# A change to a kernel

A Trainium2 kernel in raw Bass. Each change is traced through the code before it is run; then its result is given, and at the end why.

## The inputs

From the reference program:

~~~python
D_MODEL = 2048
BATCH = 1
SEQ = 256
DEPTH = 1
MEM_LEN = 256
MLA_HEADS = 8
MLA_NOPE_DIM = 128
MLA_ROPE_DIM = 64
MLA_QK_DIM = MLA_NOPE_DIM + MLA_ROPE_DIM
MLA_V_DIM = 128
MLA_Q_RANK = 512
MLA_KV_RANK = 256
SB_HEADS = 8
SB_HEAD_DIM = 128
MLA_OUT = MLA_HEADS * MLA_V_DIM
SB_OUT = SB_HEADS * SB_HEAD_DIM
D_MIX = MLA_OUT + SB_OUT
IN_SPLITS = (MLA_Q_RANK,
             MLA_Q_RANK + MLA_KV_RANK,
             MLA_Q_RANK + MLA_KV_RANK + MLA_ROPE_DIM,
             MLA_Q_RANK + MLA_KV_RANK + MLA_ROPE_DIM + SB_OUT,
             MLA_Q_RANK + MLA_KV_RANK + MLA_ROPE_DIM + 2 * SB_OUT)
IN_COLS = MLA_Q_RANK + MLA_KV_RANK + MLA_ROPE_DIM + 3 * SB_OUT
MEM_HEADS = 4
MEM_HEAD_DIM = 128
N_GROUPS = 4
EXPERTS_PER_GROUP = 8
N_EXPERTS = N_GROUPS * EXPERTS_PER_GROUP
TOP_K = 2
D_EXPERT = 512
Q_BLOCK = 128
ROPE_THETA = 10000.0
EPS = 1e-6
kernel_name = "hymba_mla_stickbreaking_hiermoe_block"
~~~

The reference program's inputs, by name, type and shape:

~~~text
x: float32 [1, 256, 2048]
mem: float32 [1, 256, 2048]
positions: int32 [1, 256]
norm_mix: float32 [1, 2048]
w_in: float32 [1, 2048, 3904]
norm_q_lat: float32 [1, 512]
w_q_b: float32 [1, 512, 1536]
norm_kv_lat: float32 [1, 256]
w_kv_b: float32 [1, 256, 2048]
norm_mla_out: float32 [1, 1024]
norm_sb_out: float32 [1, 1024]
w_out: float32 [1, 2048, 2048]
norm_mem_x: float32 [1, 2048]
norm_mem_src: float32 [1, 2048]
w_mem_q: float32 [1, 2048, 512]
w_mem_kv: float32 [1, 2048, 1024]
w_mem_o: float32 [1, 512, 2048]
norm_ffn: float32 [1, 2048]
w_group: float32 [1, 2048, 4]
b_group: float32 [1, 4]
w_expert_router: float32 [1, 2048, 32]
b_expert: float32 [1, 32]
w_gate: float32 [1, 32, 2048, 512]
w_up: float32 [1, 32, 2048, 512]
w_down: float32 [1, 32, 512, 2048]
norm_final: float32 [2048]
~~~

## The kernel

This version passes the check below. Parts that the changes do not touch are left out, as marked.

~~~python
from contextlib import ExitStack
import concourse.bass as bass
from concourse import mybir
F32 = mybir.dt.float32
F32R = mybir.dt.float32r
I32 = mybir.dt.int32
U32 = mybir.dt.uint32
ALU = mybir.AluOpType
ACT = mybir.ActivationFunctionType
AX = mybir.AxisListType.X
P = 128
SEQ, D = 256, 2048
TT = SEQ // P
KD = D // P
Q_RANK, KV_RANK, ROPE = 512, 256, 64
HEADS, HD = 8, 128
# ... lines 17 to 25 left out
EPS = 1e-6
SC_MLA = float(HD + ROPE) ** -0.5
SC_SB = float(HD) ** -0.5
BLK = 3 * P
# ... lines 30 to 35 stand in the diff
Q_LAT, KV_LAT, SB_Q, SB_K, SB_V, Q_PE, Q_NOPE, K_NOPE, V_MLA = 0, 1, 2, 4, 6, 8, 9, 11, 13
MEM_K, MEM_V, W_OUT, MEM_Q, MEM_O, CHUNKS = 15, 16, 17, 25, 26, 30
def chunk_tiles(c):
    if Q_PE <= c < K_NOPE:
        return Q_RANK // P
    if K_NOPE <= c < MEM_K:
        return KV_RANK // P
    if W_OUT <= c < MEM_Q:
        return HEADS
    return MEM_HEADS if c >= MEM_O else KD
def chunk_cols(c):
    return KV_RANK + ROPE if c == KV_LAT else UN
UNITS = []
for _c in range(CHUNKS):
    if _c == W_OUT:
        UNITS += [(_c + g, i) for i0, i1 in ((0, 3), (3, 4)) for g in range(2) for i in range(i0, i1)]
    elif _c != W_OUT + 1:
        UNITS += [(_c, i) for i in range(chunk_tiles(_c) // UK)]
POS = {unit: n for n, unit in enumerate(UNITS)}
START = [POS[(c, 0)] for c in range(CHUNKS)]
# ... lines 56 to 62 stand in the diff
SPLITS = [("mix", KD), ("q", 4), ("kv", 2), ("mem", KD), ("out", KD), ("memx", KD), ("memo", MEM_HEADS)]
SPLIT0 = {}
_n = 0
for _name, _k in SPLITS:
# ... lines 67 to 76 left out
def layer(nc, x, mem, positions, norm_mix, w_in, norm_q_lat, w_q_b, norm_kv_lat, w_kv_b,
# ... lines 78 to 82 left out
    def S(name):
        if name not in sems:
            sems[name] = ctx.enter_context(nc.semaphore(name))
        return sems[name]
    with ctx:
        base = nc.sbuf_base + (-nc.sbuf_base) % 64
        at = [base]
        limit = nc.sbuf_usable_end
        def place(name, shape, dt=F32, offset=None):
            size = 4
            for s in shape[1:]:
                size *= s
            if offset is None:
                offset = at[0]
                at[0] += size + (-size) % 64
            assert offset + size <= limit, (name, offset + size, limit)
            return nc.alloc_sbuf_tensor_at(name, shape, dt, offset=offset)
        x_res = place("x_res", [P, TT, D])
        a_hi_at = at[0]
        a_hi = place("a_hi", [P, KD, SEQ], F32R)
        a_lo_at = at[0]
        a_lo = place("a_lo", [P, KD, SEQ], F32R)
        w_at = at[0]
        w_raw = place("w_raw", [P, RING, UK, UN])
# ... lines 107 to 112 stand in the diff
        ones = place("ones", [P, P])
        above_at = at[0]
        above = place("above", [P, P])
        sb_mask = place("sb_mask", [P, BLK])
        mla_mask_at = at[0]
        mla_mask = place("mla_mask", [P, BLK])
        before = sb_mask[:, 0:P]
        g_nat_at = at[0]
# ... lines 121 to 123 left out
        sums = place("sums", [P, 16])
        rstd = place("rstd", [P, 16])
# ... lines 126 to 136 left out
        e_at = at[0]
        qsb_t = place("qsb_t", [P, HEADS, SEQ])
        ksb_t = place("ksb_t", [P, HEADS, SEQ])
        v_sb = place("v_sb", [P, TT, HEADS * HD])
        q_t = place("q_t", [P, HEADS, SEQ])
        qpe_t = place("qpe_t", [P, HEADS // 2, SEQ])
        k_at = at[0]
        k_t = place("k_t", [P, HEADS, SEQ])
        kpe_t = place("kpe_t", [P, SEQ])
        v_mla = place("v_mla", [P, TT, HEADS * HD])
        o_at = at[0]
# ... lines 148 to 153 stand in the diff
        ckv_hi = place("ckv_hi", [P, 2, SEQ], F32R, offset=at[0])
        ckv_lo = place("ckv_lo", [P, 2, SEQ], F32R, offset=at[0] + 2048)
        gu = [place("gu0", [P, 2, 2, KD // 2, FE], offset=e_at),
              place("gu1", [P, 2, 2, KD // 2, FE], offset=w_at)]
        down0 = place("down0", [P, 2, D], offset=e_at + 4 * 16 * 1024)
        down1 = place("down1", [P, 2, D], offset=a_lo_at)
        a2_hi = place("a2_hi", [P, KD, SEQ], F32R, offset=e_at)
        a2_lo = place("a2_lo", [P, KD, SEQ], F32R, offset=e_at + 16 * 1024)
        at[0] -= (Q_RANK + KV_RANK + ROPE) * TT * 4
        p_mla = place("p_mla", [P, 2, BLK])
        pt_mla = place("pt_mla", [P, BLK])
        sb_e = place("sb_e", [P, BLK])
# ... lines 166 to 172 stand in the diff
        row_r = place("row_r", [P, HEADS, TT])
        pm = place("pm", [P, 2, TT, SEQ], offset=a_hi_at)
        pmt = place("pmt", [P, 2, TT, SEQ], offset=a_hi_at + 4096)
        mrow = place("mrow", [P, 4, MEM_HEADS, TT], offset=a_hi_at + 8192)
        o_mem = place("o_mem", [P, TT, UN], offset=w_at + 48 * 1024)
        memo_lo = place("memo_lo", [P, MEM_HEADS, SEQ], F32R, offset=w_at + 52 * 1024)
        h_t = place("h_t", [P, 2, 4, SEQ], offset=a_hi_at + 4096)
        junk1 = place("junk1", [P, UN], offset=e_at + 40 * 1024)
        junk2 = place("junk2", [P, UN], offset=a_hi_at + 12 * 1024)
# ... lines 182 to 187 left out
        x_slots = place("x_slots", [P, UN], offset=end_at + 2048)
        y_sb = place("y_sb", [P, UN], offset=end_at + 4096)
# ... lines 190 to 196 left out
        g_fin = place("g_fin", [P, D], offset=e_at)
        squares = place("squares", [P, UN], offset=w_at)
        squares_v = place("squares_v", [P, UN], offset=w_at + 2048)
        x_gain = place("x_gain", [P, BY_GAIN, UN], offset=w_at + 4096)
        comb_t, act_t = turned_6[:, 0:TT, :], turned_6[:, TT, :]
        h_nat = place("h_nat", [P, TT, KD, P], offset=a_hi_at)
        ps = [ctx.enter_context(nc.psum_tensor(f"ps{i}", [P, 512], F32)) for i in range(8)]
        def unit_src(c, i):
            rows = slice(i * UK * P, (i + 1) * UK * P)
            def cols(w, n0, n=UN):
                return w[0, rows, n0:n0 + n].rearrange("(k p) n -> p k n", p=P)
# ... lines 208 to 210 left out
            if MEM_K <= c <= MEM_V:
                return [cols(w_mem_kv, (c - MEM_K) * UN)]
            if c < Q_PE:
                n0 = {Q_LAT: 0, KV_LAT: Q_RANK}.get(c, Q_RANK + KV_RANK + ROPE + (c - SB_Q) * UN)
                return [cols(w_in, n0, chunk_cols(c))]
            if c == Q_PE:
                return [headed(w_q_b, HD + ROPE, 0, HEADS, HD, HD + ROPE)]
            if c < K_NOPE:
                return [headed(w_q_b, HD + ROPE, 4 * (c - Q_NOPE), 4, 0, HD)]
            if c < V_MLA:
                return [headed(w_kv_b, 2 * HD, 4 * (c - K_NOPE), 4, 0, HD)]
            if c < W_OUT:
                return [headed(w_kv_b, 2 * HD, 4 * (c - V_MLA), 4, HD, 2 * HD)]
            if c < MEM_Q:
                q, g = divmod(c - W_OUT, 2)
                rows = slice((g * HEADS + i * UK) * P, (g * HEADS + (i + 1) * UK) * P)
                return [w_out[0, rows, q * UN:(q + 1) * UN].rearrange("(k p) n -> p k n", p=P)]
            if c == MEM_Q:
                return [cols(w_mem_q, 0)]
            return [cols(w_mem_o, (c - MEM_O) * UN)]
# ... lines 231 to 234 left out
        def turned_dst(c):
            if c == MEM_K:
                return km_t[:, :, :]
            if c in (SB_Q, SB_Q + 1):
                return qsb_t[:, 4 * (c - SB_Q):4 * (c - SB_Q) + 4, :]
# ... lines 240 to 249 left out
        bank0 = {}
# ... lines 251 to 266 left out
        SS_MEM, SS_X, SS_Q, SS_KV, SS_A, SS_B, SS_X1, SS_X2, = range(0, 16, 2)
        block = ctx.enter_context(nc.Block())
        @block.sync
        def _(sp):
# ... lines 271 to 281 left out
            for u, (c, i) in enumerate(UNITS):
# ... lines 283 to 288 left out
                if u >= RING:
                    sp.wait_ge(S("w_split"), u - RING + 1)
                dst = w_raw[:, u % RING, :, 0:chunk_cols(c)]
                (src,) = unit_src(c, i)
                if len(src.shape) == 4:
                    for k in range(UK):
                        sp.dma_start(dst[:, k, :].rearrange("p (h c) -> p h c", h=src.shape[2]),
                                     src[:, k]).then_inc(S(f"w_loaded{u % RING}"), 16)
                else:
                    sp.dma_start(dst, src).then_inc(S(f"w_loaded{u % RING}"), 16)
# ... lines 299 to 317 left out
            sp.wait_ge(S("w_used"), START[MEM_O])
# ... lines 319 to 360 left out
        def _(pe):
# ... lines 362 to 375 left out
            def out_turn(n):
                p, b = OUT_PAIRS[n], SPLIT0["out"] // 2 + n
                pe.wait_ge(S("o_copied"), 2 * (p % 4) + 2)
                if n < 6:
                    pe.wait_ge(S("split_lo"), 2 * bank_before(b) + 2)
                for i in range(2):
                    for t in range(TT):
                        k = 2 * p + i
                        mm = pe.transpose(ps[SPLIT_BANK[b]][:, i * SEQ + t * P:i * SEQ + (t + 1) * P],
                                          o_cat[:, t, k * P:(k + 1) * P], ident[:, :])
                mm.then_inc(S("split_turned"), 1)
# ... lines 387 to 407 left out
            def turn(c):
                j = TURNED.index(c)
                if c in (KV_LAT, Q_PE):
                    pe.wait_ge(S("roped"), 1 if c == KV_LAT else 2)
                else:
                    pe.wait_ge(*chunk_out(c))
                for b in range(1 if c == KV_LAT else 2):
                    m = bank0[c] + b
                    bank = ps[turn_bank(m)]
                    if m >= 4:
                        pe.wait_ge(S("turn_copied"), turn_free(m))
                    for i in range(1 if c == KV_LAT else 2):
                        for t in range(TT):
                            f = 2 * b + i
                            mm = pe.transpose(bank[:, i * SEQ + t * P:i * SEQ + (t + 1) * P],
                                              nat[:, j % 2, t, f * P:(f + 1) * P], ident[:, :])
                    mm.then_inc(S("turned"), 1)
# ... lines 425 to 440 left out
            for c in range(KV_LAT, Q_PE):
# ... lines 442 to 444 left out
                if c == SB_K + 1:
                    pe.wait_ge(S("turn_copied"), bank0[SB_K])
# ... lines 447 to 451 left out
                if SB_Q <= c - 1 < SB_V:
                    turn(c - 1)
                if c == SB_K:
                    pe.wait_ge(S("turn_copied"), bank0[SB_Q + 1])
                    split_turn("q", c_q)
            turn(KV_LAT)
            pe.wait_ge(S("turn_copied"), bank0[KV_LAT])
            pe.wait_ge(S("mem_loaded"), 16)
            for n, (c, i) in enumerate(LATENT):
# ... lines 461 to 464 left out
                if n < KD // 2:
                    split_turn("mem", mem_sb, 2 * n, 2 * n + 2)
                if c == Q_NOPE + 1:
                    turn((Q_PE, Q_NOPE)[i])
                if K_NOPE <= c <= V_MLA:
                    turn(c - 1)
            def scores(h):
                s, z = ps[0], ps[1]
                if h == 0:
                    pe.wait_ge(*chunk_out(V_MLA + 1))
# ... lines 475 to 480 stand in the diff
                    o = s[:, 0:P] if t == 0 else s[:, P:BLK]
                    q = slice(t * P, (t + 1) * P)
                    pe.matmul(o, q_t[:, h, q], k_t[:, h, 0:n], start=True, stop=False)
# ... lines 484 to 492 stand in the diff
                project_units(c, [i], HEADS * (c - W_OUT))
            def turn_probs(h):
                pe.wait_ge(S("mla_probs"), h + 1)
# ... lines 496 to 501 left out
            def later(h):
                pe.wait_ge(S("sb_masked"), h + 1)
                if h >= 1:
                    pe.wait_ge(S("sb_summed"), h)
                m = sb_m
                pe.matmul(ps[5][:, 0:SEQ], above[:, :], m[:, 0:SEQ], start=True, stop=False)
                pe.matmul(ps[5][:, P:SEQ], ones[:, :], m[:, SEQ:BLK], start=False, stop=True)
                pe.matmul(ps[5][:, SEQ:BLK], above[:, :], m[:, SEQ:BLK], start=True,
                          stop=True).then_inc(S("sb_later"), 1)
            def values(h):
                o = ps[6]
                if h >= 1:
# ... lines 514 to 520 stand in the diff
                    pe.matmul(o[:, (2 * m + 1) * P:(2 * m + 2) * P], w[:, P:SEQ], v[:, 0, d],
                              start=True, stop=False)
                    mm = pe.matmul(o[:, (2 * m + 1) * P:(2 * m + 2) * P], w[:, SEQ:BLK],
                                   v[:, 1, d], start=False, stop=True)
                mm.then_inc(S("o_made"), 1)
            pe.wait_ge(S("split_lo"), SPLIT0["mem"] + 2)
            project_units(MEM_K, [0])
            pe.wait_ge(S("turn_copied"), bank0[MEM_K])
            scores(0)
# ... lines 530 to 551 stand in the diff
                values(h)
            project_out(W_OUT, 2)
            pe.wait_ge(S("probs_copied"), HEADS)
            pe.wait_ge(S("sb_summed"), HEADS)
            out_turn(6)
            out_turn(7)
            for i in range(3):
# ... lines 559 to 567 stand in the diff
            project_units(MEM_Q, range(0, 3), 0, a2_hi, a2_lo)
            pe.wait_ge(*chunk_out(MEM_Q - 1))
            split_turn("memx", x_res, KD - 4, KD)
# ... lines 571 to 577 stand in the diff
                for t in range(TT):
                    mm = pe.matmul(ps[h][:, t * SEQ:(t + 1) * SEQ], qm_t[:, h, t * P:(t + 1) * P],
                                   km_t[:, h, :], start=True, stop=True)
                mm.then_inc(S("mem_scores"), 1)
# ... lines 582 to 598 left out
            pe.wait_ge(*chunk_out(MEM_Q - 1))
# ... lines 600 to 772 left out
        def _(sc):
            done = [0]
            def rounded(upto):
                for u in range(done[0], min(upto, len(UNITS))):
                    c, i = UNITS[u]
                    n = chunk_cols(c)
                    per = sum(16 * (UK if len(unit_src(*UNITS[v])[0].shape) == 4 else 1)
                              for v in range(u % RING, u + 1, RING))
                    sc.wait_ge(S(f"w_loaded{u % RING}"), per)
                    if u >= RING:
                        sc.wait_ge(S("w_used"), u - RING + 1)
                    sc.activation(w_hi[:, u % RING, :, 0:n], w_raw[:, u % RING, :, 0:n],
                                  ACT.Copy).then_inc(S("w_rounded"), 1)
                done[0] = max(done[0], upto)
            def square(src, acc, junk):
                sc.activation(junk, src, ACT.Square, accum_out=acc).then_inc(S("squared"), 1)
            sq = [0]
            def squares_of(src, col, junk):
                for t in range(TT):
                    square(src[:, t], sums[:, col + t:col + t + 1], junk)
                    sq[0] += 1
                    sc.wait_ge(S("squared"), sq[0])
# ... lines 795 to 805 left out
            def out_head(n):
                p, b = OUT_PAIRS[n], SPLIT0["out"] // 2 + n
                sc.wait_ge(S("w_used"), POS[(MEM_V, p)] + 1)
                sc.wait_ge(S("split_turned"), b + 1)
                for i in range(2):
                    k = 2 * p + i
                    sc.activation(a_hi[:, k, :], ps[SPLIT_BANK[b]][:, i * SEQ:(i + 1) * SEQ], ACT.Copy,
                                  scale=g_t[:, 54 + k:55 + k]).then_inc(S("split_hi"), 1)
            def chunk_copy(c, dst, col=None):
                sc.wait_ge(S("w_used"), DONE[c])
                for t in range(TT):
                    ins = sc.activation(dst(t), ps[acc_bank(c) + t][:, 0:chunk_cols(c)], ACT.Copy,
                                        scale=rstd[:, col + t:col + t + 1])
                ins.then_inc(S("chunk_copied"), 1)
            def to_nat(c, col):
                j = TURNED.index(c)
                if j >= 2:
                    sc.wait_ge(S("turned"), bank0[TURNED[j - 1]])
                chunk_copy(c, lambda t: nat[:, j % 2, t, :], col)
            def x_squares(q, chunk_junk):
                for t in range(TT):
                    if xsq[0]:
                        sc.wait_ge(S("x_squared"), xsq[0])
                    sc.activation(chunk_junk[:, :], x_res[:, t, q * UN:(q + 1) * UN], ACT.Square,
# ... lines 830 to 838 left out
            for kk in range(KD // 2):
                split_head("mix", 0, k_from=2 * kk, k_to=2 * kk + 2)
                rounded(kk + 1)
# ... lines 842 to 844 left out
            junk = v_mla[:, :, :].rearrange("p t d -> p (t d)")
            for t in range(TT):
                rounded(START[KV_LAT] + 2 * t + 2)
                square(x_res[:, t], sums[:, SS_X + t:SS_X + t + 1], junk)
                sq[0] += 1
                sc.wait_ge(S("squared"), sq[0])
            rounded(DONE[Q_LAT] + RING)
            sc.wait_ge(S("rstd"), 1)
            for c in range(Q_LAT, Q_PE):
                rounded(DONE[c] + RING)
                if c == Q_LAT:
                    chunk_copy(c, lambda t: c_q[:, t, :], SS_X)
                    sc.wait_ge(*chunk_out(c))
                    squares_of(c_q, SS_Q, junk[:, 0:Q_RANK])
                elif c == KV_LAT:
                    chunk_copy(c, lambda t: c_kv[:, t, :], SS_X)
                    sc.wait_ge(*chunk_out(c))
                    squares_of(c_kv[:, :, 0:KV_RANK], SS_KV, junk[:, 0:KV_RANK])
                    sc.dma_start(mem_sb[:, :, :], mem[0].rearrange("(t p) d -> p t d", p=P)).then_inc(
# ... lines 864 to 871 left out
                else:
                    n0 = (c - SB_V) * UN
                    chunk_copy(c, lambda t: v_sb[:, t, n0:n0 + UN], SS_X)
# ... lines 875 to 878 left out
            sc.wait_ge(S("rstd"), 3)
            for n, (c, i) in enumerate(LATENT):
                rounded(POS[(c, i)] + RING)
                if n < KD // 2:
                    split_head("mem", 16, START[Q_PE], k_from=2 * n, k_to=2 * n + 2)
                if POS[(c, i)] + 1 < DONE[c]:
# ... lines 885 to 895 stand in the diff
                    for g in range(2):
                        d = (g * HEADS + h) * HD
                        if steps[0]:
                            sc.wait_ge(S("head_squared"), steps[0])
                        sc.activation(head_junk[:, :], o_cat[:, t, d:d + HD], ACT.Square,
                                      accum_out=head_ss[:, t, g, h:h + 1]).then_inc(
# ... lines 902 to 908 stand in the diff
                    h = i - 1
                    sc.wait_ge(S("probs_turned"), h + 1)
                    if h >= 1:
                        sc.wait_ge(S("o_made"), h)
                    sc.activation(pt_mla[:, :], ps[4][:, 0:BLK], ACT.Copy).then_inc(
# ... lines 914 to 919 stand in the diff
                    sc.activation(sb_e[:, :], ps[1][:, 0:BLK], ACT.Abs).then_inc(S("sb_abs"), 1)
                    sc.wait_ge(S("sb_abs"), h + 1)
                    sc.activation(sb_e[:, :], sb_e[:, :], ACT.Exp, scale=-SC_SB).then_inc(
                        S("sb_expabs"), 1)
                    sc.wait_ge(S("sb_expabs"), h + 1)
                    if h >= 1:
                        sc.wait_ge(S("sb_logs"), h)
                    sc.activation(sb_l[:, :], sb_e[:, :], ACT.Ln, bias=1.0).then_inc(
                        S("sb_log1p"), 1)
                    sc.wait_ge(S("mla_max"), h + 1)
                    for t, cols in enumerate((slice(0, P), slice(P, BLK))):
                        ins = sc.activation(p_mla[:, h % 2, cols], p_mla[:, h % 2, cols], ACT.Exp,
                                            bias=row_n[:, h, t:t + 1],
# ... lines 933 to 949 stand in the diff
            rounded(POS[(W_OUT + 1, 0)] + RING)
            out_head(6)
            out_head(7)
            def memx_heads(q):
                split_head("memx", 32, hi=a2_hi, k_from=4 * q, k_to=4 * q + 4)
                x_squares(q, junk1)
            for c in range(W_OUT, MEM_Q):
# ... lines 957 to 966 stand in the diff
                    h = i
                    sc.wait_ge(S("mem_max"), h + 1)
                    if h >= 2:
                        sc.wait_ge(S("mem_pturned"), h - 1)
                    for t in range(TT):
                        ins = sc.activation(pm[:, h % 2, t, :], ps[h][:, t * SEQ:(t + 1) * SEQ],
                                            ACT.Exp, bias=mrow[:, 1, h, t:t + 1], scale=SC_SB,
# ... lines 974 to 983 left out
            split_head("memo", None, START[MEM_O])
            for q in range(4):
# ... lines 986 to 988 left out
                rounded(DONE[MEM_O + q] + RING)
# ... lines 990 to 996 left out
            sc.wait_ge(S("rstd"), 7)
            sc.wait_ge(S("w_used"), len(UNITS))
            sc.wait_ge(S("logits"), 4)
            for t in range(TT):
                sc.activation(h_nat[:, t], x_res[:, t, :].rearrange("q (p k) -> q k p", k=KD), ACT.Copy,
                              scale=rstd[:, SS_X2 + t:SS_X2 + t + 1]).then_inc(S(f"h_ready{t}"), 1)
# ... lines 1003 to 1057 left out
            for g in range(BY_GAIN):
                sc.wait_ge(S("gain_applied"), g + 1)
                sc.activation(x_res[:, 1, g * UN:(g + 1) * UN], x_gain[:, g, :], ACT.Copy,
                              scale=rstd[:, 1:2]).then_inc(S("final_scaled"), 1)
        @block.vector
        def _(ve):
            done = [0]
            steps = [0]
            def link(ins):
                steps[0] += 1
                ins.then_inc(S("vector_step"), 1)
                ve.wait_ge(S("vector_step"), steps[0])
            def split_w(upto):
                for u in range(done[0], min(upto, len(UNITS))):
                    n = chunk_cols(UNITS[u][0])
                    ve.wait_ge(S("w_rounded"), u + 1)
                    ve.tensor_tensor(w_lo[:, u % RING, :, 0:n], w_raw[:, u % RING, :, 0:n],
                                     w_hi[:, u % RING, :, 0:n], ALU.subtract).then_inc(
                                         S("w_split"), 1)
                done[0] = max(done[0], upto)
            def split_rest(name, g0, a0=0, hi=a_hi, lo=a_lo, k_from=0, k_to=None):
                k0, kn = SPLIT0[name], SPLIT_K[name]
                for k in range(k_from, kn if k_to is None else k_to):
                    b, i = (k0 + k) // 2, k % 2
                    ve.wait_ge(S("split_hi"), k0 + k - i + 2)
                    ve.scalar_tensor_tensor(
                        out=lo[:, a0 + k, :], in0=ps[SPLIT_BANK[b]][:, i * SEQ:(i + 1) * SEQ],
                        scalar=1.0 if g0 is None else g_t[:, g0 + k:g0 + k + 1],
                        in1=hi[:, a0 + k, :], op0=ALU.mult, op1=ALU.subtract).then_inc(
                            S("split_lo"), 1)
            def out_rest(n):
                p, b = OUT_PAIRS[n], SPLIT0["out"] // 2 + n
                ve.wait_ge(S("split_hi"), 2 * b + 2)
                for i in range(2):
                    k = 2 * p + i
                    ve.scalar_tensor_tensor(
                        out=a_lo[:, k, :], in0=ps[SPLIT_BANK[b]][:, i * SEQ:(i + 1) * SEQ],
                        scalar=g_t[:, 54 + k:55 + k], in1=a_hi[:, k, :], op0=ALU.mult,
                        op1=ALU.subtract).then_inc(S("split_lo"), 1)
            def copy_turned(c):
                dst = None if c == KV_LAT else turned_dst(c)
                for b in range(1 if c == KV_LAT else 2):
                    m = bank0[c] + b
                    ve.wait_ge(S("turned"), m + 1)
                    if c == KV_LAT:
                        ve.tensor_copy(kpe_t[:, :], ps[turn_bank(m)][:, 0:SEQ]).then_inc(
                            S("turn_copied"), 1)
                    else:
                        ve.tensor_copy(dst[:, 2 * b:2 * b + 2, :].rearrange("p h t -> p (h t)"),
                                       ps[turn_bank(m)][:, :]).then_inc(S("turn_copied"), 1)
# ... lines 1108 to 1129 left out
            split_w(DONE[Q_LAT] + RING)
# ... lines 1131 to 1147 left out
            link(ve.tensor_scalar(turns[:, :, :], ang, 1.0 / (2 * pi), magic, ALU.mult, ALU.add))
            link(ve.tensor_scalar(turns[:, :, :], turns[:, :, :], -magic, None, ALU.add))
            for cc in (c1, c2, c3):
                link(ve.scalar_tensor_tensor(out=ang, in0=turns[:, :, :], scalar=-cc, in1=ang,
                                             op0=ALU.mult, op1=ALU.add))
            link(ve.tensor_scalar(cosv, ang, pi / 2, None, ALU.add))
            link(ve.tensor_scalar(turns[:, :, :], cosv, pi, -2 * pi, ALU.is_gt, ALU.mult))
            link(ve.tensor_tensor(cosv, cosv, turns[:, :, :], ALU.add))
            ve.tensor_scalar(rope_cs[:, :, :, :], rope_cs[:, :, :, :], 3.1415925, -3.1415925, ALU.min,
                             ALU.max).then_inc(S("angles"), 1)
            for c in range(Q_LAT, Q_PE):
                split_w(DONE[c] + RING)
                if c == SB_K + 1:
                    split_rest("kv", 52, hi=ckv_hi, lo=ckv_lo)
                if SB_Q <= c - 1 < SB_V:
                    copy_turned(c - 1)
                    if c == SB_K:
                        split_rest("q", 48, hi=cq_hi, lo=cq_lo)
                    if c - 1 == SB_K + 1:
                        j = TURNED.index(KV_LAT)
                        ve.wait_ge(S("rope_ready"), 1)
                        ve.wait_ge(S("turned"), bank0[SB_K + 1])
# ... lines 1170 to 1176 left out
            copy_turned(KV_LAT)
            for n, (c, i) in enumerate(LATENT):
                split_w(POS[(c, i)] + RING)
# ... lines 1180 to 1188 left out
                if c == Q_NOPE + 1:
                    copy_turned((Q_PE, Q_NOPE)[i])
                if K_NOPE <= c <= V_MLA:
                    copy_turned(c - 1)
            ve.wait_ge(S("w_used"), START[MEM_K])
            for i in range(HEADS + 1):
                split_w(START[MEM_K] + 2 * i + RING)
                if i >= 1:
                    h = i - 1
# ... lines 1198 to 1205 stand in the diff
                    ve.scalar_tensor_tensor(out=p_mla[:, h % 2], in0=ps[0][:, 0:BLK], scalar=SC_MLA,
                                            in1=mla_mask[:, :], op0=ALU.mult, op1=ALU.add).then_inc(
                                                S("mla_masked"), 1)
                    ve.wait_ge(S("mla_masked"), h + 1)
                    ve.tensor_reduce(row_m[:, h, 0:1], p_mla[:, h % 2, 0:P], AX, ALU.max)
# ... lines 1211 to 1236 stand in the diff
                    link(ve.reciprocal(row_r[:, h, :], row_s[:, h, :]))
                    o = ps[6]
                    for t in range(TT):
# ... lines 1240 to 1244 left out
            split_w(POS[(W_OUT + 1, 0)] + RING)
            out_rest(6)
            out_rest(7)
            ve.wait_ge(S("head_squared"), 4 * HEADS)
            for g, col in enumerate((SS_A, SS_B)):
                ins = ve.tensor_reduce(sums[:, col:col + TT].rearrange("p (t a) -> p t a", a=1),
                                       head_ss[:, :, g, :], AX, ALU.add)
            ins.then_inc(S("sums_made"), 1)
            def add_chunk(c, n0):
                ve.wait_ge(S("w_used"), DONE[c])
                for t in range(TT):
                    xs = x_res[:, t, n0:n0 + UN]
                    ins = ve.tensor_tensor(xs, ps[acc_bank(c) + t][:, :], xs, ALU.add)
                ins.then_inc(S("chunk_added"), 1)
            def add_heads(c):
                q, g = divmod(c - W_OUT, 2)
                col = (SS_A, SS_B)[g]
                ve.wait_ge(S("w_used"), DONE[c])
                for t in range(TT):
                    xs = x_res[:, t, q * UN:(q + 1) * UN]
                    if g:
                        ve.wait_ge(S("half_added"), 2 * q + t + 1)
                    ins = ve.scalar_tensor_tensor(out=xs, in0=ps[acc_bank(c) + t][:, :],
                                                  scalar=rstd[:, col + t:col + t + 1], in1=xs,
                                                  op0=ALU.mult, op1=ALU.add)
# ... lines 1270 to 1276 left out
            def x_sums(col, squares_):
                ve.wait_ge(S("x_squared"), squares_)
                ve.tensor_reduce(sums[:, col:col + TT].rearrange("p (t a) -> p t a", a=1),
                                 chunk_ss[:, :, :], AX, ALU.add).then_inc(S("sums_made"), 1)
            def memx_rests(q):
# ... lines 1282 to 1297 stand in the diff
                    "p (t m) -> p t m", t=TT), AX, ALU.max))
                ve.tensor_scalar(mrow[:, 1, i, :], mrow[:, 0, i, :], -SC_SB, None, ALU.mult).then_inc(
                    S("mem_max"), 1)
# ... lines 1301 to 1318 left out
            for q in range(4):
                if q >= 1:
                    router_copy(q - 1)
                add_chunk(MEM_O + q, q * UN)
                split_w(DONE[MEM_O + q] + RING)
# ... lines 1324 to 1352 left out
            ve.wait_ge(S("rstd"), 7)
            ve.wait_ge(S("logits"), 4)
            ve.wait_ge(S("router_consts"), 3)
            for t in range(TT):
                ins = ve.scalar_tensor_tensor(out=lg[:, t, 0:36], in0=ps[6 + t][:, 0:36],
                                              scalar=rstd[:, SS_X2 + t:SS_X2 + t + 1],
                                              in1=b_r[:, :], op0=ALU.mult, op1=ALU.add)
# ... lines 1360 to 1365 left out
            ve.tensor_tensor(gx, gl, bc(gm8[:, :, 0:1], TT, GROUPS), ALU.subtract).then_inc(
# ... lines 1367 to 1383 left out
            ve.tensor_tensor(sel, picks[:, 0], picks[:, 1], ALU.add).then_inc(S("chosen"), 1)
            ve.tensor_tensor(gap.rearrange("p (t a) -> p t a", a=1), em8[:, :, 1:2], em8[:, :, 0:1],
                             ALU.subtract).then_inc(S("second_gap"), 1)
# ... lines 1387 to 1408 left out
            def pick_hot(n):
# ... lines 1410 to 1415 left out
                ve.tensor_tensor(hot[:, :, :], hot_f[:, 0], hot_f[:, 1], ALU.add).then_inc(
# ... lines 1417 to 1431 left out
            def expert(n, m=None):
# ... lines 1433 to 1438 left out
                for t in range(TT):
                    ve.scalar_tensor_tensor(
                        out=comb[:, t], in0=bc(hot_f[:, 1, t:t + 1, :], NJ, SLOTS),
                        scalar=gate_w[:, 1, t:t + 1], in1=bc(comb_0[:, t:t + 1, :], NJ, SLOTS),
                        op0=ALU.mult, op1=ALU.add).then_inc(S("comb_ready"), 1)
                ve.wait_ge(S("gathered"), n + 1)
                ve.wait_ge(S("comb_ready"), TT * (n + 1))
                ve.tensor_scalar(rel[:, :, :], rel[:, :, :], -float(SLOTS), None,
                                 ALU.add).then_inc(S("rel_moved"), 1)
# ... lines 1448 to 1486 left out
            for t in range(TT):
                ve.scalar_tensor_tensor(
                    out=comb[:, t], in0=bc(hot_f[:, 1, t:t + 1, :], NJ, SLOTS),
                    scalar=gate_w[:, 1, t:t + 1], in1=bc(comb_0[:, t:t + 1, :], NJ, SLOTS),
                    op0=ALU.mult, op1=ALU.add).then_inc(S("comb_ready"), 1)
# ... lines 1492 to 1496 left out
            for g in range(NJ):
                ve.wait_ge(S("last_combined"), NJ + g + 1)
                xs = x_res[:, 1, g * UN:(g + 1) * UN]
                ve.tensor_tensor(xs, ps[NJ + g][:, :], xs, ALU.add).then_inc(S("last_added"), 1)
            ve.wait_ge(S("final_squared"), NJ)
            ve.tensor_reduce(sums[:, 0:1], chunk_ss[:, 0, :], AX, ALU.add).then_inc(
                S("final_summed"), 1)
            for g in (2, 3):
# ... lines 1505 to 1507 left out
                xs = x_res[:, 1, g * UN:(g + 1) * UN]
# ... lines 1509 to 1513 left out
            ve.tensor_reduce(sums[:, 1:2], chunk_ss[:, 1, :], AX, ALU.add).then_inc(
# ... lines 1515 to 1517 left out
            for g in range(NJ):
                cols = slice(g * UN, (g + 1) * UN)
                ve.scalar_tensor_tensor(out=x_res[:, 0, cols], in0=ps[g][:, :], scalar=rstd[:, 0:1],
# ... lines 1521 to 1523 left out
            cols = slice(BY_GAIN * UN, D)
            ve.scalar_tensor_tensor(out=x_res[:, 1, cols], in0=x_res[:, 1, cols], scalar=rstd[:, 1:2],
# ... lines 1526 to 1528 left out
        def _(gp):
            steps = [0]
            def link(ins):
                steps[0] += 1
                ins.then_inc(S("gp_step"), 1)
                gp.wait_ge(S("gp_step"), steps[0])
            link(gp.memset(ident[:, :], 0.0))
            gp.affine_select(out=ident[:, :], in_=ident[:, :], compare_op=ALU.not_equal, fill=1.0, base=0,
                             pattern=[[-1, P]], channel_multiplier=1).then_inc(S("ident_made"), 1)
            half = ROPE // 2
            for i in range(half):
                ins = gp.memset(small[:, i:i + 1], float(10000.0 ** (-2.0 * i / ROPE)))
            ins.then_inc(S("inv_freq"), 1)
            gp.memset(ones[:, :], 1.0)
            gp.memset(sb_mask[:, :], 1.0)
            link(gp.memset(mla_mask[:, :], 0.0))
            gp.affine_select(out=above[:, :], in_=ones[:, :], compare_op=ALU.is_gt, fill=0.0, base=0,
                             pattern=[[-1, P]], channel_multiplier=1)
            for lo in (0, SEQ):
                gp.affine_select(out=sb_mask[:, lo:lo + P], in_=sb_mask[:, lo:lo + P],
                                 compare_op=ALU.is_gt, fill=0.0, base=0, pattern=[[1, P]],
                                 channel_multiplier=-1)
                gp.affine_select(out=mla_mask[:, lo:lo + P], in_=mla_mask[:, lo:lo + P],
                                 compare_op=ALU.is_ge, fill=-1.0e30, base=0, pattern=[[-1, P]],
                                 channel_multiplier=1)
            link(gp.iota(iota32[:, :], [[1, SLOTS]], base=0, channel_multiplier=0,
                         allow_small_or_imprecise_dtypes=True))
            gp.sem_inc(S("consts"), 1)
            gp.memset(minus_half[:, :], -0.5)
            def norms(cols, width, made, count):
                gp.wait_ge(S(made), count)
                for col in cols:
                    r = rstd[:, col:col + TT]
                    link(gp.tensor_scalar(r, sums[:, col:col + TT], 1.0 / width, EPS, ALU.mult, ALU.add))
                    ins = gp.tensor_tensor(r, r, minus_half[:, :], ALU.pow)
                ins.then_inc(S("rstd"), 1)
            norms([SS_X], D, "squared", TT)
# ... lines 1566 to 1583 stand in the diff
            gp.dma_start(w_r[:, :, EXPERTS:36], w_group[0].rearrange("(k p) g -> p k g", p=P)).then_inc(
                S("router_loaded"), 16)
            gp.dma_start(w_r[:, :, 0:EXPERTS], w_expert_router[0].rearrange("(k p) g -> p k g", p=P)
                         ).then_inc(S("router_loaded"), 16)
            gp.dma_start(b_r[:, EXPERTS:36], b_group[0:1, :].to_broadcast([P, GROUPS])).then_inc(
                S("router_loaded"), 16)
            gp.dma_start(b_r[:, 0:EXPERTS], b_expert[0:1, :].to_broadcast([P, EXPERTS])).then_inc(
                S("router_loaded"), 16)
            for t in range(TT):
                ins = gp.memset(rt[:, 40 * t + 36:40 * t + 40], -3.0e38)
            ins.then_inc(S("router_consts"), 1)
            gp.iota(rt[:, 712:712 + EXPERTS], [[1, GROUPS], [0, PER_GROUP]], base=0, channel_multiplier=0,
                    allow_small_or_imprecise_dtypes=True).then_inc(S("router_consts"), 1)
            gp.iota(rt[:, 744:744 + EXPERTS], [[SLOTS, EXPERTS]], base=0, channel_multiplier=0,
                    allow_small_or_imprecise_dtypes=True).then_inc(S("router_consts"), 1)
            norms([SS_X2], D, "sums_made", 3)
            gp.wait_ge(S("rstd"), 7)
            def apply_gain(g):
                gp.wait_ge(S("last_added"), g + 1)
                cols = slice(g * UN, (g + 1) * UN)
                gp.tensor_tensor(x_gain[:, g, :], x_res[:, 1, cols], g_fin[:, cols],
                                 ALU.mult).then_inc(S("gain_applied"), 1)
            gp.wait_ge(S("final_gain_loaded"), 16)
            for t in range(TT):
                apply_gain(t)
                gp.wait_ge(S("final_summed"), t + 1)
                link(gp.tensor_scalar(rstd[:, t:t + 1], sums[:, t:t + 1], 1.0 / D, EPS, ALU.mult,
                                      ALU.add))
                gp.tensor_tensor(rstd[:, t:t + 1], rstd[:, t:t + 1], minus_half[:, 0:1],
# ... lines 1613 to 1618 left out
def kernel(**inputs):
# ... lines 1620 to 1630 left out
    args.append(nc.dram_tensor("out_0", (1, SEQ, D), F32, kind="ExternalOutput").ap())
# ... lines 1632 to 1634 left out
~~~

## The check

Each version is built for the chip and then run in the instruction-level simulator with its race detector on. The run must end, and the outputs must be finite and agree with the reference within bounds. A version can fail by a data race, a semaphore race, a deadlock, NaN or inf, wrong values, a read of memory that it has not written, or a refusal by the build. The simulator fills memory that was never written with NaN and refuses most reads of bytes that still belong to an earlier tile.

## Change 1, to the kernel above

~~~diff
--- before.py
+++ after.py
@@ -30,6 +30,8 @@
 RING = 4
 BY_GAIN = 3
 X_PARTS = 4
+EARLY_OUT = {5: 0, 6: 1, 7: 3}
+LATE_OUT = {6: 2, 7: 4}
 MIX_TURNS = [(2,), (3, 4), (5,), (6,), (7,), (), (), ()]
 UK = 2
 UN = 512
@@ -56,7 +58,7 @@
 DONE = [POS[(c, chunk_tiles(c) // UK - 1)] + 1 for c in range(CHUNKS)]
 LATENT = [(c, i) for c in range(Q_PE, MEM_K) for i in range(chunk_tiles(c) // UK)]
 MEM_UNITS = [(c, i) for c in (MEM_K, MEM_V) for i in range(KD // UK)]
-OUT_PAIRS = [0, 1, 2, 4, 5, 6, 3, 7]
+OUT_PAIRS = [0, 1, 4, 2, 5, 6, 3, 7]
 TURNED = [SB_Q, SB_Q + 1, SB_K, SB_K + 1, KV_LAT, Q_PE, Q_NOPE, Q_NOPE + 1, K_NOPE, K_NOPE + 1,
           MEM_K, MEM_Q]
 BY_VECTOR = list(range(W_OUT, MEM_Q)) + list(range(MEM_O, CHUNKS))
@@ -107,6 +109,7 @@
         w_hi = place("w_hi", [P, RING, UK, UN], F32R)
         w_lo = place("w_lo", [P, RING, UK, UN], F32R)
         nat = place("nat", [P, 2, TT, UN])
+        km_at = at[0]
         km_t = place("km_t", [P, MEM_HEADS, SEQ])
         v_mem = place("v_mem", [P, TT, UN])
         ident = place("ident", [P, P])
@@ -148,6 +151,7 @@
         o_cat = place("o_cat", [P, TT, D])
         c_q = place("c_q", [P, TT, Q_RANK])
         c_kv = place("c_kv", [P, TT, KV_RANK + ROPE])
+        mem_junk = place("mem_junk", [P, D], offset=km_at)
         mem_sb = place("mem_sb", [P, TT, D], offset=o_at)
         cq_hi = place("cq_hi", [P, 4, SEQ], F32R, offset=k_at)
         cq_lo = place("cq_lo", [P, 4, SEQ], F32R, offset=k_at + 4096)
@@ -166,7 +170,6 @@
         sb_l = place("sb_l", [P, BLK])
         sb_b = place("sb_b", [P, 2, BLK])
         sb_m = place("sb_m", [P, BLK])
-        sb_a = place("sb_a", [P, BLK])
         row_m = place("row_m", [P, HEADS, TT])
         row_n = place("row_n", [P, HEADS, TT])
         row_s = place("row_s", [P, HEADS, TT])
@@ -475,6 +478,9 @@
                 else:
                     pe.wait_ge(S("mla_masked"), h)
                     pe.wait_ge(S("sb_logs"), h)
+                pe.matmul(z[:, 0:SEQ], ksb_t[:, h, 0:P], qsb_t[:, h, :], start=True, stop=True)
+                pe.matmul(z[:, SEQ:BLK], ksb_t[:, h, P:SEQ], qsb_t[:, h, P:SEQ], start=True,
+                          stop=True).then_inc(S("sb_scored"), 1)
                 po = ROPE * (h % 2)
                 for t in range(TT):
                     n = (t + 1) * P
@@ -484,9 +490,6 @@
                     mm = pe.matmul(o, qpe_t[po:po + ROPE, h // 2, q], kpe_t[po:po + ROPE, 0:n],
                                    start=False, stop=True)
                 mm.then_inc(S("mla_scored"), 1)
-                pe.matmul(z[:, 0:SEQ], ksb_t[:, h, 0:P], qsb_t[:, h, :], start=True, stop=True)
-                pe.matmul(z[:, SEQ:BLK], ksb_t[:, h, P:SEQ], qsb_t[:, h, P:SEQ], start=True,
-                          stop=True).then_inc(S("sb_scored"), 1)
             def project_out(c, i):
                 n = OUT_PAIRS.index(4 * (c - W_OUT) + i)
                 pe.wait_ge(S("split_lo"), SPLIT0["out"] + 2 * n + 2)
@@ -514,7 +517,7 @@
                     pe.wait_ge(S("o_copied"), h)
                 d = slice(h * HD, (h + 1) * HD)
                 for m, (ready, w, v) in enumerate((("probs_copied", pt_mla, v_mla),
-                                                   ("sb_weights", sb_a, v_sb))):
+                                                   ("sb_weights", sb_b[:, h % 2], v_sb))):
                     pe.wait_ge(S(ready), h + 1)
                     pe.matmul(o[:, 2 * m * P:(2 * m + 1) * P], w[:, 0:P], v[:, 0, d],
                               start=True, stop=True)
@@ -530,22 +533,21 @@
             pe.wait_ge(S("split_lo"), SPLIT0["mem"] + KD)
             project_units(MEM_K, [1])
             for h in range(HEADS):
+                later(h)
                 turn_probs(h)
-                later(h)
                 if h < HEADS - 1:
                     c, j = MEM_UNITS[2 * h + 2]
                     project_units(c, [j])
-                    if h >= 4:
-                        out_turn(h - 4)
+                    if h + 1 in EARLY_OUT:
+                        out_turn(EARLY_OUT[h + 1])
                     scores(h + 1)
                     c, j = MEM_UNITS[2 * h + 3]
                     project_units(c, [j])
-                    if h == HEADS - 2:
-                        out_turn(3)
+                    if h + 1 in LATE_OUT:
+                        out_turn(LATE_OUT[h + 1])
                 else:
                     pe.wait_ge(S("mla_masked"), HEADS)
                     pe.wait_ge(S("sb_logs"), HEADS)
-                    out_turn(4)
                     project_out(W_OUT, 0)
                     out_turn(5)
                     project_out(W_OUT, 1)
@@ -559,9 +561,11 @@
                 project_out(W_OUT + 1, i)
             project_out(W_OUT, 3)
             project_out(W_OUT + 1, 3)
+            turn(MEM_K)
             for q in range(1, D // UN):
                 project(W_OUT + 2 * q)
                 pe.wait_ge(*chunk_out(W_OUT + 2 * q - 1))
+                pe.wait_ge(S("turn_copied"), bank0[MEM_K] + 2)
                 split_turn("memx", x_res, 4 * (q - 1), 4 * q)
                 project(W_OUT + 2 * q + 1, a0=HEADS)
             pe.wait_ge(S("split_lo"), SPLIT0["memx"] + KD - 4)
@@ -571,7 +575,6 @@
             project_units(MEM_Q, range(3, 6), 0, a2_hi, a2_lo)
             pe.wait_ge(S("split_lo"), SPLIT0["memx"] + KD)
             project_units(MEM_Q, range(6, 8), 0, a2_hi, a2_lo)
-            turn(MEM_K)
             turn(MEM_Q)
             pe.wait_ge(S("turn_copied"), bank0[MEM_Q] + 2)
             def mem_scores(h):
@@ -885,11 +888,12 @@
                     continue
                 if c < V_MLA:
                     to_nat(c, SS_Q if c < K_NOPE else SS_KV)
-                    if c == Q_NOPE:
-                        squares_of(mem_sb, SS_MEM, junk)
                 else:
-                    n0 = (c - V_MLA) * UN
-                    chunk_copy(c, lambda t: v_mla[:, t, n0:n0 + UN], SS_KV)
+                    t = c - V_MLA
+                    chunk_copy(c, lambda s: v_mla[:, s, t * UN:(t + 1) * UN], SS_KV)
+                    square(mem_sb[:, t], sums[:, SS_MEM + t:SS_MEM + t + 1], mem_junk[:, :])
+                    sq[0] += 1
+                    sc.wait_ge(S("squared"), sq[0])
             def head_norm(h):
                 sc.wait_ge(S("o_copied"), h + 1)
                 for t in range(TT):
@@ -902,7 +906,6 @@
                                           S("head_squared"), 1)
                         steps[0] += 1
             steps = [0]
-            sc.wait_ge(S("rstd"), 4)
             for i in range(HEADS + 1):
                 rounded(START[MEM_K] + 2 * i + RING)
                 if i >= 1:
@@ -914,6 +917,8 @@
                         S("probs_copied"), 1)
                     sc.wait_ge(S("sb_summed"), h + 1)
                     sc.activation(sb_b[:, h % 2], sb_b[:, h % 2], ACT.Exp).then_inc(S("sb_exp"), 1)
+                if i in EARLY_OUT:
+                    out_head(EARLY_OUT[i])
                 if i < HEADS:
                     h = i
                     sc.wait_ge(S("sb_scored"), h + 1)
@@ -933,17 +938,16 @@
                                             accum_out=row_s[:, h, t:t + 1])
                     ins.then_inc(S("mla_probs"), 1)
                 if i == 3:
+                    sc.wait_ge(S("rstd"), 4)
                     to_nat(MEM_K, SS_MEM)
-                if 5 <= i < HEADS:
-                    out_head(i - 5)
+                if i in LATE_OUT:
+                    out_head(LATE_OUT[i])
                 if i == HEADS - 1:
-                    out_head(3)
                     chunk_copy(MEM_V, lambda t: v_mem[:, t, :], SS_MEM)
                 if 2 <= i < HEADS:
                     head_norm(i - 2)
-            out_head(4)
+            out_head(5)
             rounded(POS[(W_OUT, 1)] + RING)
-            out_head(5)
             head_norm(HEADS - 2)
             rounded(POS[(W_OUT, 2)] + RING)
             head_norm(HEADS - 1)
@@ -957,10 +961,12 @@
                 rounded(DONE[c] + RING)
                 if c > W_OUT and (c - W_OUT) % 2 == 0:
                     memx_heads((c - W_OUT) // 2 - 1)
+            rounded(START[MEM_Q] + 3 + RING)
             memx_heads(3)
-            rounded(DONE[MEM_Q] + RING)
+            rounded(DONE[MEM_Q] + RING - 1)
             sc.wait_ge(S("rstd"), 6)
             to_nat(MEM_Q, SS_X1)
+            rounded(DONE[MEM_Q] + RING)
             sc.wait_ge(S("w_used"), START[MEM_O])
             for i in range(MEM_HEADS + 1):
                 if i < MEM_HEADS:
@@ -1198,8 +1204,21 @@
                     ve.wait_ge(S("sb_later"), h + 1)
                     ve.tensor_tensor(sb_b[:, h % 2], ps[5][:, 0:BLK], sb_b[:, h % 2],
                                      ALU.add).then_inc(S("sb_summed"), 1)
+                if i in EARLY_OUT:
+                    out_rest(EARLY_OUT[i])
                 if i < HEADS:
                     h = i
+                    ve.wait_ge(S("sb_scored"), h + 1)
+                    link(ve.tensor_scalar(sb_b[:, h % 2], ps[1][:, 0:BLK], SC_SB, 0.0, ALU.mult,
+                                          ALU.min))
+                    ve.wait_ge(S("sb_log1p"), h + 1)
+                    link(ve.tensor_tensor(sb_b[:, h % 2], sb_b[:, h % 2], sb_l[:, :],
+                                          ALU.subtract))
+                    if h >= 1:
+                        ve.wait_ge(S("sb_later"), h)
+                    ve.scalar_tensor_tensor(out=sb_m[:, :], in0=ps[1][:, 0:BLK],
+                                            scalar=-SC_SB, in1=sb_b[:, h % 2], op0=ALU.mult,
+                                            op1=ALU.add).then_inc(S("sb_logs"), 1)
                     ve.wait_ge(S("mla_scored"), h + 1)
                     if h >= 2:
                         ve.wait_ge(S("probs_turned"), h - 1)
@@ -1211,26 +1230,11 @@
                     link(ve.tensor_reduce(row_m[:, h, 1:2], p_mla[:, h % 2, P:BLK], AX, ALU.max))
                     ve.tensor_scalar(row_n[:, h, :], row_m[:, h, :], -1.0, None, ALU.mult).then_inc(
                         S("mla_max"), 1)
-                    ve.wait_ge(S("sb_log1p"), h + 1)
-                    if h >= 2:
-                        ve.wait_ge(S("sb_weights"), h - 1)
-                    link(ve.tensor_scalar(sb_b[:, h % 2], ps[1][:, 0:BLK], SC_SB, 0.0, ALU.mult,
-                                          ALU.min))
-                    link(ve.tensor_tensor(sb_b[:, h % 2], sb_b[:, h % 2], sb_l[:, :],
-                                          ALU.subtract))
-                    if h >= 1:
-                        ve.wait_ge(S("sb_later"), h)
-                    ve.scalar_tensor_tensor(out=sb_m[:, :], in0=ps[1][:, 0:BLK],
-                                            scalar=-SC_SB, in1=sb_b[:, h % 2], op0=ALU.mult,
-                                            op1=ALU.add).then_inc(S("sb_logs"), 1)
-                if 5 <= i < HEADS:
-                    out_rest(i - 5)
-                if i == HEADS - 1:
-                    out_rest(3)
+                if i in LATE_OUT:
+                    out_rest(LATE_OUT[i])
                 if i == HEADS:
-                    out_rest(4)
+                    out_rest(5)
                     split_w(POS[(W_OUT, 1)] + RING)
-                    out_rest(5)
                 if i >= 1:
                     h = i - 1
                     ve.wait_ge(S("o_made"), h + 1)
@@ -1282,16 +1286,19 @@
                 split_rest("memx", 32, hi=a2_hi, lo=a2_lo, k_from=4 * q, k_to=4 * q + 4)
             ve.wait_ge(S("rstd"), 5)
             for c in range(W_OUT, MEM_Q):
-                split_w(DONE[c] + RING)
+                split_w(DONE[c] + RING - (1 if c == W_OUT else 0))
                 add_heads(c)
+                if c == W_OUT + 1:
+                    copy_turned(MEM_K)
                 if c > W_OUT and (c - W_OUT) % 2 == 0:
                     memx_rests((c - W_OUT) // 2 - 1)
+            split_w(START[MEM_Q] + 3 + RING)
             memx_rests(3)
             split_w(DONE[MEM_Q] + RING - 2)
             x_sums(SS_X1, 4 * TT)
+            split_w(DONE[MEM_Q] + RING - 1)
+            copy_turned(MEM_Q)
             split_w(DONE[MEM_Q] + RING)
-            copy_turned(MEM_K)
-            copy_turned(MEM_Q)
             for i in range(MEM_HEADS):
                 ve.wait_ge(S("mem_scores"), i + 1)
                 link(ve.tensor_reduce(mrow[:, 0, i, :], ps[i][:, :].rearrange(
@@ -1566,18 +1573,18 @@
             norms([SS_Q], Q_RANK, "squared", 2 * TT)
             norms([SS_KV], KV_RANK, "squared", 3 * TT)
             norms([SS_MEM], D, "squared", 4 * TT)
+            def diagonals(v):
+                return v.rearrange("p (b c) -> p b c", c=P)[:, 0:3:2, :]
             for i in range(HEADS + 1):
                 if i >= 1:
                     h = i - 1
                     gp.wait_ge(S("sb_exp"), h + 1)
-                    if h >= 1:
-                        gp.wait_ge(S("o_made"), h)
-                    gp.tensor_tensor(sb_a[:, :], sb_b[:, h % 2], sb_mask[:, :], ALU.mult).then_inc(
-                        S("sb_weights"), 1)
+                    gp.tensor_tensor(diagonals(sb_b[:, h % 2]), diagonals(sb_b[:, h % 2]),
+                                     diagonals(sb_mask[:, :]), ALU.mult).then_inc(S("sb_weights"), 1)
                 if i < HEADS:
                     gp.wait_ge(S("sb_logs"), i + 1)
-                    gp.tensor_tensor(sb_m[:, :], sb_m[:, :], sb_mask[:, :], ALU.mult).then_inc(
-                        S("sb_masked"), 1)
+                    gp.tensor_tensor(diagonals(sb_m[:, :]), diagonals(sb_m[:, :]),
+                                     diagonals(sb_mask[:, :]), ALU.mult).then_inc(S("sb_masked"), 1)
             norms([SS_A, SS_B], HEADS * HD, "sums_made", 1)
             norms([SS_X1], D, "sums_made", 2)
             gp.wait_ge(S("turned"), bank0[MEM_Q] + 2)
~~~

### Trace

**Step 1. The hunks, in order.**
- `EARLY_OUT = {5: 0, 6: 1, 7: 3}` and `LATE_OUT = {6: 2, 7: 4}` are new constants.
- `OUT_PAIRS` becomes `[0, 1, 4, 2, 5, 6, 3, 7]`.
- `km_at` is recorded, and `mem_junk` `[P, D]` is placed over `km_t` and `v_mem`.
- `sb_a` is removed.
- PE `scores`: the two `z = ps[1]` matmuls (`sb_scored`) move ahead of the `ps[0]` matmuls (`mla_scored`).
- PE `values` reads `sb_b[:, h % 2]` in place of `sb_a`.
- PE head loop: `later` comes before `turn_probs`, and `out_turn` follows the two tables.
- PE `turn(MEM_K)` moves before the `q` loop, with a new wait `turn_copied >= bank0[MEM_K] + 2`.
- ScalarE: the squares of `mem_sb` move to the `V_MLA` chunks and write `mem_junk`.
- ScalarE: the `rstd >= 4` wait moves to `i == 3`, `out_head` follows the tables, and the `rounded` limits change.
- VectorE: the stick-breaking block (`sb_b`, `ps[1]`, `sb_l`, `sb_m`) moves ahead of the MLA block. Its first instruction now waits on `sb_scored`, the `sb_log1p` wait moves down one instruction, and the `sb_weights >= h - 1` wait is gone.
- VectorE: `out_rest`, `copy_turned(MEM_K)` and the `split_w` limits move.
- GpSimd: the masks are applied in place on `sb_b` and `sb_m`, through `diagonals`, and the `o_made` wait is dropped.

**Step 2. Who touches `ps[1]` after `sb_scored`?** In the passing version VectorE ran `ve.wait_ge(S("sb_log1p"), h + 1)` before its first read of `ps[1]`. ScalarE increments `sb_log1p` after the chain `Abs`, `Exp`, `Ln`, so its read of `ps[1]` was complete by then. After the change the two engines run as follows.
- ScalarE: `sc.wait_ge(S("sb_scored"), h + 1)`, then `sc.activation(sb_e[:, :], ps[1][:, 0:BLK], ACT.Abs).then_inc(S("sb_abs"), 1)`.
- VectorE: `ve.wait_ge(S("sb_scored"), h + 1)`, then `ve.tensor_scalar(sb_b[:, h % 2], ps[1][:, 0:BLK], SC_SB, 0.0, ALU.mult, ALU.min)`, and only afterwards `ve.wait_ge(S("sb_log1p"), h + 1)`.

Both instructions read columns 0 to 383 of bank `ps[1]` on all 128 partitions, so all four quadrants.

**Step 3. Does another wait order these two reads?** At `i = 0` VectorE has waited on `w_used >= START[MEM_K]`, a PE count. It has also waited on `w_rounded` up to `START[MEM_K] + 4` through `split_w`. ScalarE issues those increments in `rounded(START[MEM_K] + 2 * i + RING)`, which stands before the `Abs`, so they say nothing about it. ScalarE waits only on `sb_scored >= 1` before the `Abs`. Both engines are released by the same increment.

At `i = 3` VectorE has waited on `sb_later >= 3` and `sb_scored >= 4`. ScalarE has waited on `probs_turned >= 3`, `o_made >= 2`, `sb_summed >= 3` and `sb_scored >= 4`. The `sb_summed` increment comes from the VectorE add that precedes the `tensor_scalar`, so it does not cover the read.

At `i = 7` the `split_hi` wait in `out_rest(3)` is met by `out_head(3)`, which also precedes the `Abs`. On no trip does either read wait for the other.

The Trainium skill, "PSUM — Partial Sum Buffer", states that two engines on one bank and quadrant at once raise a collision error, a ScalarE read against a VectorE read included. This is an unordered bank conflict, present from head 0.

**Step 4. Is the write into `sb_b[:, h % 2]` safe without `sb_weights >= h - 1`?** At `i = 2` the write hits slot 0, last masked by GpSimd for head 0 and now read by PE in `values(0)`. At `i = 1` VectorE ran `ve.wait_ge(S("o_made"), h + 1)` with `h = 0`. `o_made` is attached to the last matmul of `values(0)`, which waited on `sb_weights >= 1`. At `i = 7` the same wait at `i = 6` gave `o_made >= 6`, covering head 5 in slot 1. That wait closes both hazards.

**Step 5. Do the `diagonals` masks give the same values?** `BLK = 384` is three blocks of 128, and `0:3:2` picks blocks 0 and 2. The `affine_select` loop shapes `sb_mask` only at `lo = 0` and `lo = 256`, and block 1 keeps the `memset` value 1.0. Skipping block 1 changes nothing. All operands are in SBUF, which GpSimd may use. The in-place mask follows `sb_exp >= h + 1`, and PE reads after `sb_weights >= h + 1`.

**Step 6. Can the new `out_turn` order deadlock?** `out_turn(n)` waits on `o_copied >= 2 * (p % 4) + 2`.
- `h = 4`: `out_turn(0)` has `p = 0` and needs 2.
- `h = 5`: `out_turn(1)` has `p = 1` and needs 4, and `out_turn(2)` has `p = 4` and needs 2.
- `h = 6`: `out_turn(3)` has `p = 2` and needs 6, and `out_turn(4)` has `p = 5` and needs 4.
- `h = 7`: `out_turn(5)` has `p = 6` and needs 6.

The tightest is 6, after `values(5)`. VectorE copies head 5 at the end of `i = 6`, after `out_rest(2)`, whose turn PE issued at `h = 5`. `out_head(n)` waits on `w_used >= POS[(MEM_V, p)] + 1`. For `n = 3` that is memory unit 10, for `n = 2` unit 12 (issued at `h = 5`), and for `n = 4` unit 13. Each precedes its turn. All three engines take `n` in the order 0 to 7. `bank_before` is in lines left out. The printed waits form no cycle.

**Step 7. Is `mem_junk` safe?** `km_t` is 4 × 256 × 4 = 4096 bytes and `v_mem` is 2 × 512 × 4 = 4096 bytes, which together match the 8192 bytes of `mem_junk`. Both squares end in `sc.wait_ge(S("squared"), sq[0])`, which orders them against each other and against the later `v_mem` copy. The count still reaches `4 * TT = 8`. `o_cat` shares `o_at` with `mem_sb`. Its first write follows `o_made >= 1`, which follows `probs_copied`, issued by ScalarE after the squares completed. These accesses are ordered.

**Step 8. The moved `rstd >= 4` wait and the tail.** The wait still stands before `to_nat(MEM_K, SS_MEM)`, the first printed use of `SS_MEM`. `turn(MEM_K)` now sits after `project_out(W_OUT + 1, 3)`. VectorE answers with `copy_turned(MEM_K)` after `add_heads(W_OUT + 1)`, and PE waits for both copies before `split_turn("memx", ...)`. `turn_bank`, `acc_bank` and `SPLIT_BANK` are in lines left out, so bank overlap there cannot be judged.

**Step 9. Weighing.** The space use shrinks, and the new operands are legal on their engines. The conflict on `ps[1]` arises at head 0, before the reordered `out_turn` calls and before the unjudged tail. It is unordered on every schedule, because the wait that used to separate the two reads now stands one instruction too late. The forecast is a failure as a data race, a PSUM bank conflict between the ScalarE `Abs` and the VectorE `tensor_scalar`.

Verdict before the run: it fails with a data race (chance of passing: 7 in 100).

### Result

The version failed with a data race.

~~~text
PsumBankConflict: PSUM bank conflict (core 0): DVE READ(ps1) and the earlier Activation READ(ps1) both use PSUM bank 1, partitions 0-31, and nothing orders them: the earlier instruction is Activation instruction #160 and engine DVE is only synchronized with Activation instructions through #159.
Prior Instruction I-4322 : ACT Activation wait:S[sb_scored]>=1 out=[dt.float32@sb_e_104_set:[[384, 128], [1, 384]]] in=[dt.float32@ps1_set:[[512, 128], [1, 384]], 0, 1, 0] func=ActivationFunctionType.Abs  update:S[sb_abs]++1
Current Instruction I-5286 : DVE TensorScalarPtr wait:S[sb_scored]>=1 out=[dt.float32@sb_b_106_set:[[768, 128], [1, 384]]] in=[dt.float32@ps1_set:[[512, 128], [1, 384]], 0.08838834764831845, 0] op0=AluOpType.mult reverse0=False op1=AluOpType.min reverse1=False apply_transpose=False is_tensor_scalar_addr=False is_scalar_tensor_tensor=False is_tensor_tensor_scan=False negate_second_output=False  update:S[vector_step]++1
~~~

## Trying a fix

Steps 2 and 3 found it: `I-4322` is the `Abs`, `I-5286` the `tensor_scalar` on `ps1`, both released by `sb_scored>=1`; DVE knows Activation only through #159, not #160. VectorE's first read must wait on `sb_abs`, which still precedes `Exp` and `Ln`, so the early start survives.

~~~diff
--- before.py
+++ after.py
@@ -1209,5 +1209,5 @@
                 if i < HEADS:
                     h = i
-                    ve.wait_ge(S("sb_scored"), h + 1)
+                    ve.wait_ge(S("sb_abs"), h + 1)
                     link(ve.tensor_scalar(sb_b[:, h % 2], ps[1][:, 0:BLK], SC_SB, 0.0, ALU.mult,
                                           ALU.min))
~~~

`sb_abs` reaches `h + 1` once the `Abs` of head `h` completes, and that `Abs` waited on `sb_scored`, so PE's writes are covered too. The next `Abs` follows PE's `sb_logs` wait, hence VectorE's last read. ScalarE reaches the `Abs` without needing the new VectorE result, so no cycle appears. The remaining risk is a second fault in the moved `out_turn` calls, the `rounded` and `split_w` limits or the tail, whose bank tables are left out. Chance of passing: 85 in 100.

The patched version passed the check.

The run confirms that one changed wait clears the reported conflict, and that no second fault shows in the simulator; the patched version was not run on a chip. The patch cures the fault. It gives up the overlap of the two reads of `ps[1]`; VectorE's first instruction for a head still need not wait for ScalarE's `Exp` and `Ln` on `sb_e` for that head. The moved turns and limits passed together, so none of them is proven alone.

## Why change 1 failed

The rule that decides the case comes from the Trainium skill, "PSUM — Partial Sum Buffer": two engines must not access one bank and quadrant at once, reads against reads included. Before the change, `ve.wait_ge(S("sb_log1p"), h + 1)` stood ahead of VectorE's first read and implied that the `Abs` was complete. A chip would be harmed when the reads overlap: that page reports a collision error and mostly wrong data for colliding readers.

The trace in hindsight. Step 3 decided it, on the pair found in step 2, and its forecast of head 0 matches the message.

Two sentences need correcting. Step 3 says that ScalarE waits only on `sb_scored >= 1` before the `Abs`, yet `rounded(START[MEM_K] + 2 * i + RING)` at `i = 0` also waits on `w_loaded` and `w_used`; neither wait depends on VectorE's read of `ps[1]`, so the two reads stay unordered. Step 8 calls `to_nat(MEM_K, SS_MEM)` the first printed use of `SS_MEM`, but the squares of `mem_sb` write `sums[:, SS_MEM + t:SS_MEM + t + 1]` earlier; it is ScalarE's first printed read of `rstd` at that column.

Step 6 rested on left-out lines (`bank_before`, the `o_copied` increment), and step 8 left `turn_bank`, `acc_bank` and `SPLIT_BANK` unjudged. The patched version differs in one wait only, so the simulator found no deadlock, race or wrong value in the places of steps 4 to 8. That settles nothing about the chip.

To carry over. When a change moves a PSUM access ahead of its old wait, or points it at the producer's semaphore, list the other engines' reads and writes of the same bank and quadrant. Check that in each pair one access waits for the completion of the other, directly or through a chain of waits, because a shared wait on the matmul does not order two readers.
